# A change to a kernel

A Trainium2 kernel in Tile. Each change is traced through the code before it is run; then its result is given, and at the end why.

## The inputs

From the reference program:

~~~python
D_MODEL = 2048
BATCH = 1
SEQ = 256
DEPTH = 1
HEAD_DIM = 128
N_HEADS_MOBA = 8
N_HEADS_SB = 8
D_MOBA = N_HEADS_MOBA * HEAD_DIM
D_SB = N_HEADS_SB * HEAD_DIM
D_MIX = D_MOBA + D_SB
D_QKV = 3 * D_MIX
D_FF = 4 * D_MODEL
MOBA_BLOCK = 256
MOBA_TOPK = 3
MOBA_Q_CHUNK = 16
SB_Q_BLOCK = 128
ROPE_THETA = 500000.0
ROPE_DIMS = HEAD_DIM // 4
EPS = 1e-6
NEG = -1e30
kernel_name = "hymba_moba_stickbreaking_sqrelu_block"
_drawn_inputs = setup_inputs
def setup_inputs(seed: int = 0) -> dict:
    key = jax.random.key(seed)
    ks = jax.random.split(key, 12)
    f32 = jnp.float32
    x = jax.random.normal(ks[0], (BATCH, SEQ, D_MODEL), f32)
    mix_norm_g = 1.0 + 0.02 * jax.random.normal(ks[1], (DEPTH, D_MODEL), f32)
    w_in = jax.random.normal(ks[2], (DEPTH, D_MODEL, D_QKV), f32) * D_MODEL ** -0.5
    moba_out_g = 1.0 + 0.02 * jax.random.normal(ks[3], (DEPTH, D_MOBA), f32)
    sb_out_g = 1.0 + 0.02 * jax.random.normal(ks[4], (DEPTH, D_SB), f32)
    w_out = jax.random.normal(ks[5], (DEPTH, D_MIX, D_MODEL), f32) * D_MIX ** -0.5
    mlp_norm_g = 1.0 + 0.02 * jax.random.normal(ks[6], (DEPTH, D_MODEL), f32)
    w_up = jax.random.normal(ks[7], (DEPTH, D_MODEL, D_FF), f32) * D_MODEL ** -0.5
    w_down = jax.random.normal(ks[8], (DEPTH, D_FF, D_MODEL), f32) * D_FF ** -0.5
    final_norm_g = 1.0 + 0.02 * jax.random.normal(ks[9], (D_MODEL,), f32)
    return {"x": x, "mix_norm_g": mix_norm_g, "w_in": w_in, "moba_out_g": moba_out_g,
            "sb_out_g": sb_out_g, "w_out": w_out, "mlp_norm_g": mlp_norm_g,
            "w_up": w_up, "w_down": w_down, "final_norm_g": final_norm_g}
def setup_inputs(seed=0):
    import zlib
    import numpy as np
    out = dict(_drawn_inputs(seed))
    spreads = {}
    factors = {'moba_out_g': 5.659, 'sb_out_g': 5.394, 'mlp_norm_g': 3.699, 'final_norm_g': 2.786}
    for name, (base, spread) in spreads.items():
        noise = np.random.default_rng([zlib.crc32(name.encode()), seed]).standard_normal(out[name].shape)
        drawn = base * np.exp(spread * noise) if base else spread * noise
        out[name] = __import__('jax').numpy.asarray(drawn.astype(out[name].dtype))
    for name, factor in factors.items():
        out[name] = (out[name] * factor).astype(out[name].dtype)
    return out
~~~

## The kernel

This version passes the check below.

~~~python
from contextlib import ExitStack
import numpy as np
import concourse.bass as bass
import concourse.tile as tile
from concourse import mybir
from concourse._compat import with_exitstack
F32 = mybir.dt.float32
F32R = mybir.dt.float32r
AF = mybir.ActivationFunctionType
ALU = mybir.AluOpType
AX = mybir.AxisListType
P = 128
S = 256
D = 2048
DH = 128
NH = 8
DG = NH * DH
DQKV = 6 * DG
DFF = 4 * D
HALF = 16
THETA = 500000.0
EPS = 1e-6
NEG = -1e30
SCALE = DH ** -0.5
KI = 4
CW = 512
def shape_constants():
    inv = (THETA ** (-np.arange(HALF, dtype=np.float32) / HALF)).astype(np.float32)
    ang = np.arange(S, dtype=np.float32)[None, :] * inv[:, None]
    c, s = np.cos(ang, dtype=np.float32), np.sin(ang, dtype=np.float32)
    out = np.zeros((P, 2 * S + 3 * P), np.float32)
    out[:2 * HALF, :S] = np.concatenate([c, c])
    out[:2 * HALF, S:2 * S] = np.concatenate([-s, s])
    diag = np.where(np.arange(P)[None, :] <= np.arange(P)[:, None], 0.0, NEG)
    out[:, 2 * S:2 * S + P] = diag
    out[:, 2 * S + 2 * P:] = diag
    return out
@with_exitstack
def layer(ctx: ExitStack, tc, x, mix_g, w_in, moba_g, sb_g, w_out, mlp_g, w_up, w_down, fin_g,
          consts, out):
    nc = tc.nc
    pool = lambda name, bufs=1, **k: ctx.enter_context(tc.tile_pool(name=name, bufs=bufs, **k))
    cp = pool("cp")
    rawp = pool("rawp", 3)
    hlp = pool("hlp", 3)
    acc = pool("acc", 6, space=bass.MemoryType.PSUM)
    att = pool("att", 2, space=bass.MemoryType.PSUM)
    ctx.enter_context(tc.manual_schedule())
    xs = cp.tile([P, 2, D], F32, name="xs")
    for t in range(2):
        nc.sync.dma_start(xs[:, t, :], x[t * P:(t + 1) * P, :])
    grow = cp.tile([3 * HALF, P], F32, name="grow")
    nc.scalar.dma_start(grow[0:16], mix_g.rearrange("(k p) -> k p", p=P))
    nc.scalar.dma_start(grow[16:32], mlp_g.rearrange("(k p) -> k p", p=P))
    nc.scalar.dma_start(grow[32:40], moba_g.rearrange("(k p) -> k p", p=P))
    nc.scalar.dma_start(grow[40:48], sb_g.rearrange("(k p) -> k p", p=P))
    cst = cp.tile([P, 2 * S + 3 * P], F32, name="cst")
    nc.scalar.dma_start(cst, consts)
    cosr, sinr, dmask = cst[:32, :S], cst[:32, S:2 * S], cst[:, 2 * S:]
    ident = cp.tile([P, P], F32, name="ident")
    ones = cp.tile([P, P], F32, name="ones")
    nc.gpsimd.memset(ones, 1.0)
    nc.gpsimd.affine_select(out=ident, in_=ones, pattern=[[-1, P]], compare_op=ALU.is_equal,
                            fill=0.0, base=0, channel_multiplier=1)
    mhalf = cp.tile([P, 2], F32, name="mhalf")
    nc.gpsimd.memset(mhalf, -0.5)
    onesw = cp.tile([P, S], F32, name="onesw")
    nc.gpsimd.memset(onesw, 1.0)
    items = []
    for h in range(2):
        for kind in ("q", "v", "k"):
            base = 3 * DG + {"q": 0, "k": 1, "v": 2}[kind] * DG + h * CW
            items += [("b" + kind, h, j, w_in, j * KI * P, base) for j in range(4)]
    for h in range(2):
        for kind in ("q", "v", "k"):
            base = {"q": 0, "k": 1, "v": 2}[kind] * DG + h * CW
            items += [("a" + kind, h, j, w_in, j * KI * P, base) for j in range(4)]
    for g in (1, 0):
        for c in range(4):
            items += [("o", (g, c), j, w_out, g * DG + j * KI * P, c * CW) for j in range(2)]
    for hf in range(2):
        for c in range(8):
            items += [("u", (hf, c), j, w_up, j * KI * P, hf * 4096 + c * CW) for j in range(4)]
        for c in range(4):
            items += [("d", (hf, c), j, w_down, hf * 4096 + j * KI * P, c * CW) for j in range(8)]
    raws, parts = {}, {}
    def fetch(i):
        if i >= len(items):
            return
        _, _, _, w, k0, c0 = items[i]
        raw = rawp.tile([P, KI, CW], F32, name="raw")
        raws[i] = raw
        nc.sync.dma_start(raw, w[k0:k0 + KI * P, c0:c0 + CW].rearrange("(k p) c -> p k c", p=P))
    def split(i):
        if i >= len(items):
            return
        raw = raws.pop(i)
        wh = hlp.tile([P, KI, CW], F32R, name="wh")
        wl = hlp.tile([P, KI, CW], F32R, name="wl")
        step = 1 if i == 0 else KI
        for k in range(0, KI, step):
            s = slice(k, k + step)
            nc.scalar.activation(wh[:, s], raw[:, s], AF.Copy)
            nc.vector.tensor_sub(wl[:, s], raw[:, s], wh[:, s].bitcast(F32))
        parts[i] = (wh, wl)
    def rms_scale(r, ss, n):
        nc.vector.tensor_scalar(r, ss, 1.0 / n, EPS, op0=ALU.mult, op1=ALU.add)
        nc.gpsimd.tensor_tensor(r, r, mhalf[:, :r.shape[-1]], op=ALU.pow)
    junk = cp.tile([P, CW], F32, name="junk")
    g48 = cp.tile([P, 48], F32, name="g48")
    actT = cp.tile([P, 16, 2 * S], F32R, name="actT")
    def to_columns(src, gcol, kts):
        for k0 in range(0, len(kts), 2):
            ps = att.tile([P, 512], F32, name="att")
            for n, k in enumerate(kts[k0:k0 + 2]):
                for t in range(2):
                    nc.tensor.transpose(ps[:, n * S + t * P:n * S + (t + 1) * P],
                                        src[:, t, k * P:(k + 1) * P], ident)
            for n, k in enumerate(kts[k0:k0 + 2]):
                g = g48[:, gcol + k:gcol + k + 1]
                hi, lo = actT[:, k, 0:S], actT[:, k, S:2 * S]
                nc.scalar.activation(hi, ps[:, n * S:(n + 1) * S], AF.Copy, scale=g)
                nc.vector.scalar_tensor_tensor(lo, ps[:, n * S:(n + 1) * S], g, hi.bitcast(F32),
                                               op0=ALU.mult, op1=ALU.subtract)
    fetch(0)
    fetch(1)
    fetch(2)
    ss1 = cp.tile([P, 2], F32, name="ss1")
    r1 = cp.tile([P, 2], F32, name="r1")
    start = ExitStack()
    hx = start.enter_context(tc.tile_pool(name="hxp", bufs=1)).tile([P, 2, D], F32, name="hx")
    for t in range(2):
        nc.scalar.activation(hx[:, t, :], xs[:, t, :], AF.Square, accum_out=ss1[:, t:t + 1])
        rms_scale(r1[:, t:t + 1], ss1[:, t:t + 1], D)
        nc.vector.tensor_scalar(hx[:, t, :], xs[:, t, :], r1[:, t:t + 1], None, op0=ALU.mult)
    gps = att.tile([P, 512], F32, name="att")
    nc.tensor.transpose(gps[:, :48], grow, ident[:48, :48])
    nc.vector.tensor_copy(g48, gps[:, :48])
    to_columns(hx, 0, list(range(16)))
    start.close()
    split(0)
    split(1)
    def w_stationary(i, ps, j, nj):
        wh, wl = parts.pop(i)
        for m in range(4):
            for k in range(KI):
                kt = j * KI + k
                first, last = j == 0 and k == 0, j == nj - 1 and k == KI - 1
                nc.tensor.matmul(ps[m], wh[:, k, m * P:(m + 1) * P], actT[:, kt, :], start=first, stop=False)
                nc.tensor.matmul(ps[m][:, S:2 * S], wl[:, k, m * P:(m + 1) * P], actT[:, kt, 0:S],
                                 start=False, stop=last)
    def x_stationary(i, ps, j, nj, xT, k0):
        wh, wl = parts.pop(i)
        for t in range(2):
            for k in range(KI):
                kt = k0 + j * KI + k
                first, last = j == 0 and k == 0, j == nj - 1 and k == KI - 1
                hi, lo = xT[:, kt, t * P:(t + 1) * P], xT[:, kt, S + t * P:S + (t + 1) * P]
                nc.tensor.matmul(ps[t], hi, wh[:, k, :], start=first, stop=False)
                nc.tensor.matmul(ps[t], hi, wl[:, k, :], start=False, stop=False)
                nc.tensor.matmul(ps[t], lo, wh[:, k, :], start=False, stop=last)
    LOOK = 2
    hooks = {}
    def at(i, f, *a):
        hooks.setdefault(i, []).append((f, a))
    state = {"i": 0}
    def step(work):
        i = state["i"]
        state["i"] += 1
        fetch(i + 3)
        split(i + LOOK)
        work(i)
        for f, a in hooks.pop(i, []):
            f(*a)
    with ExitStack() as phase:
        qkvp = phase.enter_context(tc.tile_pool(name="qkvp", bufs=2))
        aw = phase.enter_context(tc.tile_pool(name="aw", bufs=2))
        op = phase.enter_context(tc.tile_pool(name="op", bufs=1))
        oT = op.tile([P, 16, 2 * S], F32R, name="oT")
        osq = op.tile([P, 2, S], F32, name="osq")
        nc.gpsimd.memset(osq, 0.0)
        rg = op.tile([P, 2, 2], F32, name="rg")
        def qk_out(dst, ps, m, rope):
            low = aw.tile([P, S], F32, name="low")
            nc.scalar.copy(low, ps[:, S:2 * S])
            nc.vector.tensor_add(dst[:, m, :], ps[:, 0:S], low)
            if rope:
                rot = aw.tile([32, 2, S], F32, name="rot", bufs=1)
                nc.vector.stream_shuffle(rot[:, 0], dst[:32, m, :], [(r + HALF) % 32 for r in range(32)])
                nc.vector.tensor_mul(rot[:, 0], rot[:, 0], sinr)
                nc.vector.tensor_mul(rot[:, 1], dst[:32, m, :], cosr)
                nc.vector.tensor_add(dst[:32, m, :], rot[:, 0], rot[:, 1])
        def scores(qT, kT, m):
            ps = att.tile([P, 512], F32, name="att")
            nc.tensor.matmul(ps[:, 0:P], qT[:, m, 0:P], kT[:, m, 0:P], start=True, stop=True)
            nc.tensor.matmul(ps[:, P:3 * P], qT[:, m, P:S], kT[:, m, :], start=True, stop=True)
            return ps
        def probs_sb(qT, kT, m, box):
            ps = scores(qT, kT, m)
            a = aw.tile([P, 3 * P], F32, name="prob", bufs=4)
            s = aw.tile([P, 3 * P], F32, name="stay")
            c = aw.tile([P, 3 * P], F32, name="cum")
            nc.scalar.activation(a, ps[:, :3 * P], AF.Sigmoid, scale=SCALE)
            nc.scalar.activation(s, ps[:, :3 * P], AF.Sigmoid, scale=-SCALE)
            for b in (0, 2):
                blk = slice(b * P, (b + 1) * P)
                nc.gpsimd.affine_select(out=a[:, blk], in_=a[:, blk], pattern=[[-1, P]], compare_op=ALU.is_gt,
                                        fill=0.0, base=0, channel_multiplier=1)
                nc.gpsimd.affine_select(out=s[:, blk], in_=s[:, blk], pattern=[[-1, P]], compare_op=ALU.is_gt,
                                        fill=1.0, base=0, channel_multiplier=1)
            for lo, hi in ((0, P), (P, 3 * P)):
                nc.vector.tensor_tensor_scan(c[:, lo:hi][:, ::-1], s[:, lo:hi][:, ::-1], onesw[:, :hi - lo], 1.0,
                                             op0=ALU.mult, op1=ALU.mult)
            n = 3 * P - 1
            nc.vector.tensor_mul(a[:, :n], a[:, :n], c[:, 1:])
            box[m] = a
        def probs_moba(qT, kT, m, box):
            ps = scores(qT, kT, m)
            a = aw.tile([P, 3 * P], F32, name="prob", bufs=4)
            st = aw.tile([P, 4], F32, name="st")
            nc.vector.scalar_tensor_tensor(a, ps[:, :3 * P], SCALE, dmask, op0=ALU.mult, op1=ALU.add)
            for t, (lo, hi) in enumerate(((0, P), (P, 3 * P))):
                nc.vector.tensor_reduce(st[:, t:t + 1], a[:, lo:hi], axis=AX.X, op=ALU.max, negate=True)
                nc.scalar.activation(a[:, lo:hi], a[:, lo:hi], AF.Exp, bias=st[:, t:t + 1],
                                     accum_out=st[:, 2 + t:3 + t])
            nc.vector.reciprocal(st[:, 2:4], st[:, 2:4])
            for t, (lo, hi) in enumerate(((0, P), (P, 3 * P))):
                nc.vector.tensor_scalar(a[:, lo:hi], a[:, lo:hi], st[:, 2 + t:3 + t], None, op0=ALU.mult)
            box[m] = a
        def turn(m, box, tbox):
            a = box.pop(m)
            ps = att.tile([P, 512], F32, name="att")
            for b in range(3):
                nc.tensor.transpose(ps[:, b * P:(b + 1) * P], a[:, b * P:(b + 1) * P], ident)
            aT = aw.tile([P, 3 * P], F32, name="aT")
            nc.scalar.copy(aT, ps[:, :3 * P])
            tbox[m] = aT
        def values(g, h, m, vs, tbox):
            aT = tbox.pop(m)
            e = g * NH + h * 4 + m
            col = slice(m * P, (m + 1) * P)
            ps = att.tile([P, 512], F32, name="att")
            nc.tensor.matmul(ps[:, :S], vs[:, 0, col], aT[:, :S], start=True, stop=False)
            nc.tensor.matmul(ps[:, P:S], vs[:, 1, col], aT[:, S:3 * P], start=False, stop=True)
            gain = g48[:, 32 + e:33 + e]
            hi, lo = oT[:, e, 0:S], oT[:, e, S:2 * S]
            sq = aw.tile([P, S], F32, name="sq")
            nc.scalar.activation(hi, ps[:, :S], AF.Copy, scale=gain)
            nc.vector.scalar_tensor_tensor(lo, ps[:, :S], gain, hi.bitcast(F32), op0=ALU.mult, op1=ALU.subtract)
            nc.scalar.activation(sq, ps[:, :S], AF.Square)
            nc.gpsimd.tensor_add(osq[:, g, :], osq[:, g, :], sq)
        def group_scale(g):
            ps = att.tile([P, 512], F32, name="att")
            for t in range(2):
                nc.tensor.matmul(ps[:, t:t + 1], osq[:, g, t * P:(t + 1) * P], ones[:, 0:1], start=True, stop=True)
            nc.vector.tensor_copy(rg[:, g, :], ps[:, 0:2])
            rms_scale(rg[:, g, :], rg[:, g, :], DG)
        for gi, (g, h) in enumerate(((1, 0), (1, 1), (0, 0), (0, 1))):
            rope = g == 0
            qT = qkvp.tile([P, 4, S], F32, name="qT")
            kT = qkvp.tile([P, 4, S], F32, name="kT")
            vs = qkvp.tile([P, 2, CW], F32, name="vs")
            for kind in "qvk":
                ps = [acc.tile([P, 512], F32, name="acc") for _ in range(2 if kind == "v" else 4)]
                for j in range(4):
                    if kind == "v":
                        step(lambda i: x_stationary(i, ps, j, 4, actT, 0))
                    else:
                        step(lambda i: w_stationary(i, ps, j, 4))
                if kind == "v":
                    nc.scalar.copy(vs[:, 0, :], ps[0])
                    nc.vector.tensor_copy(vs[:, 1, :], ps[1])
                else:
                    for m in range(4):
                        qk_out(qT if kind == "q" else kT, ps[m], m, rope)
            box, tbox = {}, {}
            i0 = state["i"]
            gap = 1 if gi == 3 else 2
            probs = probs_moba if g == 0 else probs_sb
            for m in range(4):
                at(i0 + gap * m, probs, qT, kT, m, box)
                at(i0 + gap * m + gap, turn, m, box, tbox)
                at(i0 + gap * m + 2 * gap, values, g, h, m, vs, tbox)
            if h == 1:
                at(i0 + gap * 3 + 2 * gap + 1, group_scale, g)
        ssx = op.tile([P, 2, 4], F32, name="ssx")
        for g in (1, 0):
            for c in range(4):
                ps = [acc.tile([P, 512], F32, name="acc") for _ in range(2)]
                for j in range(2):
                    step(lambda i: x_stationary(i, ps, j, 2, oT, g * NH))
                cs = slice(c * CW, (c + 1) * CW)
                for t in range(2):
                    nc.vector.scalar_tensor_tensor(xs[:, t, cs], ps[t], rg[:, g, t:t + 1], xs[:, t, cs],
                                                   op0=ALU.mult, op1=ALU.add)
                    if g == 0:
                        nc.scalar.activation(junk[:, :CW], xs[:, t, cs], AF.Square, accum_out=ssx[:, t, c:c + 1])
                if g == 0:
                    to_columns(xs, 16, list(range(4 * c, 4 * c + 4)))
        r2 = cp.tile([P, 2], F32, name="r2")
        nc.vector.tensor_reduce(r2, ssx, axis=AX.X, op=ALU.add)
        nc.vector.tensor_scalar(r2, r2, 1.0 / D, EPS, op0=ALU.mult, op1=ALU.add)
        nc.vector.reciprocal(r2, r2)
    mp = pool("mp")
    mw = pool("mw", 3)
    fgb = mp.tile([P, D], F32, name="fgb")
    nc.scalar.dma_start(fgb, fin_g.rearrange("(o d) -> o d", o=1).to_broadcast([P, D]))
    uT = mp.tile([P, 32, 2 * S], F32R, name="uT")
    ssf = mp.tile([P, 2, 4], F32, name="ssf")
    rf = mp.tile([P, 2], F32, name="rf")
    def up_out(ps, f):
        low = mw.tile([P, S], F32, name="ulow")
        u = mw.tile([P, S], F32, name="u")
        hi, lo = uT[:, f, 0:S], uT[:, f, S:2 * S]
        nc.scalar.copy(low, ps[:, S:2 * S])
        nc.vector.tensor_add(u, ps[:, 0:S], low)
        nc.vector.scalar_tensor_tensor(u, u, 0.0, u, op0=ALU.max, op1=ALU.mult)
        nc.scalar.activation(hi, u, AF.Copy)
        nc.gpsimd.tensor_sub(lo, u, hi.bitcast(F32))
    for hf in range(2):
        for c in range(8):
            ps = [acc.tile([P, 512], F32, name="acc") for _ in range(4)]
            for j in range(4):
                step(lambda i: w_stationary(i, ps, j, 4))
            for m in range(4):
                up_out(ps[m], c * 4 + m)
        for c in range(4):
            ps = [acc.tile([P, 512], F32, name="acc") for _ in range(2)]
            for j in range(8):
                step(lambda i: x_stationary(i, ps, j, 8, uT, 0))
            cs = slice(c * CW, (c + 1) * CW)
            for t in range(2):
                nc.vector.scalar_tensor_tensor(xs[:, t, cs], ps[t], r2[:, t:t + 1], xs[:, t, cs],
                                               op0=ALU.mult, op1=ALU.add)
                if hf == 1:
                    nc.scalar.activation(junk[:, :CW], xs[:, t, cs], AF.Square, accum_out=ssf[:, t, c:c + 1])
                    nc.vector.tensor_mul(xs[:, t, cs], xs[:, t, cs], fgb[:, cs])
    nc.vector.tensor_reduce(rf, ssf, axis=AX.X, op=ALU.add)
    rms_scale(rf, rf, D)
    nc.vector.tensor_scalar(xs[:, 0, :], xs[:, 0, :], rf[:, 0:1], None, op0=ALU.mult)
    nc.sync.dma_start(out[0:P, :], xs[:, 0, :])
    nc.scalar.activation(xs[:, 1, :], xs[:, 1, :], AF.Copy, scale=rf[:, 1:2])
    nc.scalar.dma_start(out[P:2 * P, :], xs[:, 1, :])
_INS = ["x", "mix_norm_g", "w_in", "moba_out_g", "sb_out_g", "w_out", "mlp_norm_g", "w_up", "w_down",
        "final_norm_g"]
def kernel(**inputs):
    import concourse.bacc as _bacc
    from concourse.bass_utils import run_bass_kernel_spmd as _run
    nc = _bacc.Bacc("TRN2", target_bir_lowering=False, num_devices=1)
    arrays, args = {}, []
    for name in _INS:
        a = np.asarray(inputs[name])
        a = np.ascontiguousarray(a[0] if name != "final_norm_g" else a)
        arrays[f"in_{name}"] = a
    arrays["in_consts"] = shape_constants()
    for name, a in arrays.items():
        args.append(nc.dram_tensor(name, a.shape, mybir.dt.from_np(a.dtype), kind="ExternalInput").ap())
    o = nc.dram_tensor("out_0", (S, D), F32, kind="ExternalOutput").ap()
    with tile.TileContext(nc) as tc:
        layer(tc, *args, o)
    r = _run(nc, [arrays], core_ids=[0])
    return r.results[0]["out_0"].reshape(1, S, D)
~~~

## The check

Each version is built for the chip and then run in the instruction-level simulator with its race detector on. The run must end, and the outputs must be finite and agree with the reference within bounds. A version can fail by a data race, a semaphore race, a deadlock, NaN or inf, wrong values, a read of memory that it has not written, or a refusal by the build. The simulator fills memory that was never written with NaN and refuses most reads of bytes that still belong to an earlier tile. Tile gives a tile its slot at its first write; tiles of one tag take their slots in the order in which the code first writes them, while other ready work may be reordered; a deadlock over slots is found when the kernel is built.

## Change 1, to the kernel above

~~~diff
--- before.py
+++ after.py
@@ -47,25 +47,21 @@
     att = pool("att", 2, space=bass.MemoryType.PSUM)
     ctx.enter_context(tc.manual_schedule())
     xs = cp.tile([P, 2, D], F32, name="xs")
-    for t in range(2):
-        nc.sync.dma_start(xs[:, t, :], x[t * P:(t + 1) * P, :])
-    grow = cp.tile([3 * HALF, P], F32, name="grow")
-    nc.scalar.dma_start(grow[0:16], mix_g.rearrange("(k p) -> k p", p=P))
-    nc.scalar.dma_start(grow[16:32], mlp_g.rearrange("(k p) -> k p", p=P))
-    nc.scalar.dma_start(grow[32:40], moba_g.rearrange("(k p) -> k p", p=P))
-    nc.scalar.dma_start(grow[40:48], sb_g.rearrange("(k p) -> k p", p=P))
+    xv = x.rearrange("(t p) d -> p t d", p=P)
+    grow = cp.tile([2 * HALF, P], F32, name="grow")
+    gmix = cp.tile([HALF, P], F32, name="gmix")
     cst = cp.tile([P, 2 * S + 3 * P], F32, name="cst")
-    nc.scalar.dma_start(cst, consts)
     cosr, sinr, dmask = cst[:32, :S], cst[:32, S:2 * S], cst[:, 2 * S:]
+    def load_x(c):
+        nc.sync.dma_start(xs[:, :, c * CW:(c + 1) * CW], xv[:, :, c * CW:(c + 1) * CW])
     ident = cp.tile([P, P], F32, name="ident")
-    ones = cp.tile([P, P], F32, name="ones")
-    nc.gpsimd.memset(ones, 1.0)
+    onesw = cp.tile([P, S], F32, name="onesw")
+    nc.gpsimd.memset(onesw, 1.0)
+    ones = onesw[:, :P]
     nc.gpsimd.affine_select(out=ident, in_=ones, pattern=[[-1, P]], compare_op=ALU.is_equal,
                             fill=0.0, base=0, channel_multiplier=1)
     mhalf = cp.tile([P, 2], F32, name="mhalf")
     nc.gpsimd.memset(mhalf, -0.5)
-    onesw = cp.tile([P, S], F32, name="onesw")
-    nc.gpsimd.memset(onesw, 1.0)
     items = []
     for h in range(2):
         for kind in ("q", "v", "k"):
@@ -76,8 +72,8 @@
             base = {"q": 0, "k": 1, "v": 2}[kind] * DG + h * CW
             items += [("a" + kind, h, j, w_in, j * KI * P, base) for j in range(4)]
     for g in (1, 0):
-        for c in range(4):
-            items += [("o", (g, c), j, w_out, g * DG + j * KI * P, c * CW) for j in range(2)]
+        for c in (0, 2):
+            items += [("o", (g, n), j, w_out, g * DG + j * KI * P, n * CW) for j in range(2) for n in (c, c + 1)]
     for hf in range(2):
         for c in range(8):
             items += [("u", (hf, c), j, w_up, j * KI * P, hf * 4096 + c * CW) for j in range(4)]
@@ -90,95 +86,144 @@
         _, _, _, w, k0, c0 = items[i]
         raw = rawp.tile([P, KI, CW], F32, name="raw")
         raws[i] = raw
-        nc.sync.dma_start(raw, w[k0:k0 + KI * P, c0:c0 + CW].rearrange("(k p) c -> p k c", p=P))
-    def split(i):
+        src = w[k0:k0 + KI * P, c0:c0 + CW].rearrange("(k p) c -> p k c", p=P)
+        step = 1 if i == 0 else KI
+        for k in range(0, KI, step):
+            nc.sync.dma_start(raw[:, k:k + step], src[:, k:k + step])
+    def split_hi(i, ks=slice(0, KI)):
         if i >= len(items):
             return
-        raw = raws.pop(i)
-        wh = hlp.tile([P, KI, CW], F32R, name="wh")
-        wl = hlp.tile([P, KI, CW], F32R, name="wl")
-        step = 1 if i == 0 else KI
+        if i not in parts:
+            parts[i] = (hlp.tile([P, KI, CW], F32R, name="wh"), hlp.tile([P, KI, CW], F32R, name="wl"))
+        nc.scalar.activation(parts[i][0][:, ks], raws[i][:, ks], AF.Copy)
+    def split_lo(i, ks=slice(0, KI)):
+        if i >= len(items):
+            return
+        wh, wl = parts[i]
+        nc.vector.tensor_sub(wl[:, ks], raws[i][:, ks], wh[:, ks].bitcast(F32))
+    def split(i, step=KI):
         for k in range(0, KI, step):
-            s = slice(k, k + step)
-            nc.scalar.activation(wh[:, s], raw[:, s], AF.Copy)
-            nc.vector.tensor_sub(wl[:, s], raw[:, s], wh[:, s].bitcast(F32))
-        parts[i] = (wh, wl)
+            split_hi(i, slice(k, k + step))
+            split_lo(i, slice(k, k + step))
     def rms_scale(r, ss, n):
         nc.vector.tensor_scalar(r, ss, 1.0 / n, EPS, op0=ALU.mult, op1=ALU.add)
         nc.gpsimd.tensor_tensor(r, r, mhalf[:, :r.shape[-1]], op=ALU.pow)
     junk = cp.tile([P, CW], F32, name="junk")
     g48 = cp.tile([P, 48], F32, name="g48")
     actT = cp.tile([P, 16, 2 * S], F32R, name="actT")
-    def to_columns(src, gcol, kts):
-        for k0 in range(0, len(kts), 2):
-            ps = att.tile([P, 512], F32, name="att")
-            for n, k in enumerate(kts[k0:k0 + 2]):
-                for t in range(2):
-                    nc.tensor.transpose(ps[:, n * S + t * P:n * S + (t + 1) * P],
-                                        src[:, t, k * P:(k + 1) * P], ident)
-            for n, k in enumerate(kts[k0:k0 + 2]):
-                g = g48[:, gcol + k:gcol + k + 1]
-                hi, lo = actT[:, k, 0:S], actT[:, k, S:2 * S]
-                nc.scalar.activation(hi, ps[:, n * S:(n + 1) * S], AF.Copy, scale=g)
-                nc.vector.scalar_tensor_tensor(lo, ps[:, n * S:(n + 1) * S], g, hi.bitcast(F32),
-                                               op0=ALU.mult, op1=ALU.subtract)
-    fetch(0)
-    fetch(1)
-    fetch(2)
-    ss1 = cp.tile([P, 2], F32, name="ss1")
+    def to_columns(src, gcol, kts, bank=None, between=None):
+        ps = [(bank or att).tile([P, 512], F32, name="acc" if bank else "att") for _ in range(2)]
+        for n, k in enumerate(kts):
+            for t in range(2):
+                c = n // 2 * S + t * P
+                nc.tensor.transpose(ps[n % 2][:, c:c + P], src[:, t, k * P:(k + 1) * P], ident)
+        for n, k in enumerate(kts):
+            g = g48[:, gcol + k:gcol + k + 1]
+            src_ps = ps[n % 2][:, n // 2 * S:(n // 2 + 1) * S]
+            hi, lo = actT[:, k, 0:S], actT[:, k, S:2 * S]
+            nc.scalar.activation(hi, src_ps, AF.Copy, scale=g)
+            nc.vector.scalar_tensor_tensor(lo, src_ps, g, hi.bitcast(F32), op0=ALU.mult, op1=ALU.subtract)
+            if between and n == 1:
+                between()
+    load_x(0)
+    nc.scalar.dma_start(gmix, mix_g.rearrange("(k p) -> k p", p=P))
+    for i in range(3):
+        fetch(i)
+        load_x(i + 1)
+    ss1 = cp.tile([P, 2, 4], F32, name="ss1")
     r1 = cp.tile([P, 2], F32, name="r1")
-    start = ExitStack()
-    hx = start.enter_context(tc.tile_pool(name="hxp", bufs=1)).tile([P, 2, D], F32, name="hx")
-    for t in range(2):
-        nc.scalar.activation(hx[:, t, :], xs[:, t, :], AF.Square, accum_out=ss1[:, t:t + 1])
-        rms_scale(r1[:, t:t + 1], ss1[:, t:t + 1], D)
-        nc.vector.tensor_scalar(hx[:, t, :], xs[:, t, :], r1[:, t:t + 1], None, op0=ALU.mult)
+    r1b = cp.tile([P, S], F32, name="r1b")
+    def x_piece(c, bank=None, between=None):
+        to_columns(xs, 0, list(range(4 * c, 4 * c + 4)), bank, between)
+    def x_square(c):
+        for t in range(2):
+            nc.scalar.activation(junk, xs[:, t, c * CW:(c + 1) * CW], AF.Square, accum_out=ss1[:, t, c:c + 1])
+    def x_scale():
+        nc.vector.tensor_reduce(r1, ss1, axis=AX.X, op=ALU.add)
+        rms_scale(r1, r1, D)
+        ps = att.tile([P, 512], F32, name="att")
+        for t in range(2):
+            nc.vector.tensor_scalar(junk[:, t * P:(t + 1) * P], ident, r1[:, t:t + 1], None, op0=ALU.mult)
+            nc.tensor.matmul(ps[:, t * P:(t + 1) * P], ones, junk[:, t * P:(t + 1) * P], start=True, stop=True)
+        nc.scalar.copy(r1b, ps[:, :S])
     gps = att.tile([P, 512], F32, name="att")
-    nc.tensor.transpose(gps[:, :48], grow, ident[:48, :48])
-    nc.vector.tensor_copy(g48, gps[:, :48])
-    to_columns(hx, 0, list(range(16)))
-    start.close()
-    split(0)
-    split(1)
-    def w_stationary(i, ps, j, nj):
+    nc.tensor.transpose(gps[:, :16], gmix, ident[:16, :16])
+    nc.vector.tensor_copy(g48[:, :16], gps[:, :16])
+    x_piece(0, None, lambda: split(0, 1))
+    x_piece(1, acc)
+    split(1, 2)
+    def small_operands():
+        nc.scalar.dma_start(grow[0:16], mlp_g.rearrange("(k p) -> k p", p=P))
+        nc.scalar.dma_start(grow[16:24], moba_g.rearrange("(k p) -> k p", p=P))
+        nc.scalar.dma_start(grow[24:32], sb_g.rearrange("(k p) -> k p", p=P))
+        nc.scalar.dma_start(cst, consts)
+    def gains():
+        ps = att.tile([P, 512], F32, name="att")
+        nc.tensor.transpose(ps[:, :32], grow, ident[:32, :32])
+        nc.vector.tensor_copy(g48[:, 16:48], ps[:, :32])
+    def w_stationary(i, ps, j, nj, done):
         wh, wl = parts.pop(i)
-        for m in range(4):
-            for k in range(KI):
-                kt = j * KI + k
-                first, last = j == 0 and k == 0, j == nj - 1 and k == KI - 1
-                nc.tensor.matmul(ps[m], wh[:, k, m * P:(m + 1) * P], actT[:, kt, :], start=first, stop=False)
-                nc.tensor.matmul(ps[m][:, S:2 * S], wl[:, k, m * P:(m + 1) * P], actT[:, kt, 0:S],
-                                 start=False, stop=last)
-    def x_stationary(i, ps, j, nj, xT, k0):
-        wh, wl = parts.pop(i)
+        mk = [(m, k) for m in range(4) for k in range(KI)]
+        if i == 0:
+            mk = [(m, k) for k in range(KI) for m in range(4)]
+        for n, (m, k) in enumerate(mk):
+            kt = j * KI + k
+            first, last = j == 0 and k == 0, j == nj - 1 and k == KI - 1
+            nc.tensor.matmul(ps[m], wh[:, k, m * P:(m + 1) * P], actT[:, kt, :], start=first, stop=False)
+            nc.tensor.matmul(ps[m][:, S:2 * S], wl[:, k, m * P:(m + 1) * P], actT[:, kt, 0:S],
+                             start=False, stop=last)
+            if last:
+                done(m)
+            if n == 7:
+                yield
+    def x_part(i, ps, j, nj, xT, k0, t, done):
+        wh, wl = parts[i]
+        for k in range(KI):
+            kt = k0 + j * KI + k
+            first, last = j == 0 and k == 0, j == nj - 1 and k == KI - 1
+            hi, lo = xT[:, kt, t * P:(t + 1) * P], xT[:, kt, S + t * P:S + (t + 1) * P]
+            nc.tensor.matmul(ps[t], hi, wh[:, k, :], start=first, stop=False)
+            nc.tensor.matmul(ps[t], hi, wl[:, k, :], start=False, stop=False)
+            nc.tensor.matmul(ps[t], lo, wh[:, k, :], start=False, stop=last)
+        if last:
+            done(t)
+    def x_stationary(i, ps, j, nj, xT, k0, done):
         for t in range(2):
-            for k in range(KI):
-                kt = k0 + j * KI + k
-                first, last = j == 0 and k == 0, j == nj - 1 and k == KI - 1
-                hi, lo = xT[:, kt, t * P:(t + 1) * P], xT[:, kt, S + t * P:S + (t + 1) * P]
-                nc.tensor.matmul(ps[t], hi, wh[:, k, :], start=first, stop=False)
-                nc.tensor.matmul(ps[t], hi, wl[:, k, :], start=False, stop=False)
-                nc.tensor.matmul(ps[t], lo, wh[:, k, :], start=False, stop=last)
+            x_part(i, ps, j, nj, xT, k0, t, done)
+            if t == 0:
+                yield
+        parts.pop(i)
     LOOK = 2
     hooks = {}
-    def at(i, f, *a):
-        hooks.setdefault(i, []).append((f, a))
+    def at(slot, f, *a):
+        hooks.setdefault(slot, []).append((f, a))
+    def run_hooks(slot):
+        for f, a in hooks.pop(slot, []):
+            f(*a)
     state = {"i": 0}
     def step(work):
         i = state["i"]
         state["i"] += 1
         fetch(i + 3)
-        split(i + LOOK)
-        work(i)
-        for f, a in hooks.pop(i, []):
-            f(*a)
+        split_hi(i + LOOK)
+        for _ in work(i):
+            run_hooks(2 * i)
+            split_lo(i + LOOK)
+            del raws[i]
+        run_hooks(2 * i + 1)
+    for c in range(2):
+        at(2 * c, x_piece, c + 2)
+    at(2, small_operands)
+    for c in range(4):
+        at(5 + 2 * c, x_square, c)
+    at(10, gains)
+    at(14, x_scale)
     with ExitStack() as phase:
         qkvp = phase.enter_context(tc.tile_pool(name="qkvp", bufs=2))
         aw = phase.enter_context(tc.tile_pool(name="aw", bufs=2))
         op = phase.enter_context(tc.tile_pool(name="op", bufs=1))
         oT = op.tile([P, 16, 2 * S], F32R, name="oT")
-        osq = op.tile([P, 2, S], F32, name="osq")
-        nc.gpsimd.memset(osq, 0.0)
+        osq = op.tile([P, S], F32, name="osq")
         rg = op.tile([P, 2, 2], F32, name="rg")
         def qk_out(dst, ps, m, rope):
             low = aw.tile([P, S], F32, name="low")
@@ -190,6 +235,8 @@
                 nc.vector.tensor_mul(rot[:, 0], rot[:, 0], sinr)
                 nc.vector.tensor_mul(rot[:, 1], dst[:32, m, :], cosr)
                 nc.vector.tensor_add(dst[:32, m, :], rot[:, 0], rot[:, 1])
+        def qk_scale(dst, m):
+            nc.gpsimd.tensor_mul(dst[:, m, :], dst[:, m, :], r1b)
         def scores(qT, kT, m):
             ps = att.tile([P, 512], F32, name="att")
             nc.tensor.matmul(ps[:, 0:P], qT[:, m, 0:P], kT[:, m, 0:P], start=True, stop=True)
@@ -244,15 +291,17 @@
             nc.tensor.matmul(ps[:, P:S], vs[:, 1, col], aT[:, S:3 * P], start=False, stop=True)
             gain = g48[:, 32 + e:33 + e]
             hi, lo = oT[:, e, 0:S], oT[:, e, S:2 * S]
-            sq = aw.tile([P, S], F32, name="sq")
+            fresh = h == 0 and m == 0
+            sq = osq if fresh else aw.tile([P, S], F32, name="sq")
             nc.scalar.activation(hi, ps[:, :S], AF.Copy, scale=gain)
             nc.vector.scalar_tensor_tensor(lo, ps[:, :S], gain, hi.bitcast(F32), op0=ALU.mult, op1=ALU.subtract)
             nc.scalar.activation(sq, ps[:, :S], AF.Square)
-            nc.gpsimd.tensor_add(osq[:, g, :], osq[:, g, :], sq)
+            if not fresh:
+                nc.gpsimd.tensor_add(osq, osq, sq)
         def group_scale(g):
             ps = att.tile([P, 512], F32, name="att")
             for t in range(2):
-                nc.tensor.matmul(ps[:, t:t + 1], osq[:, g, t * P:(t + 1) * P], ones[:, 0:1], start=True, stop=True)
+                nc.tensor.matmul(ps[:, t:t + 1], osq[:, t * P:(t + 1) * P], ones[:, 0:1], start=True, stop=True)
             nc.vector.tensor_copy(rg[:, g, :], ps[:, 0:2])
             rms_scale(rg[:, g, :], rg[:, g, :], DG)
         for gi, (g, h) in enumerate(((1, 0), (1, 1), (0, 0), (0, 1))):
@@ -260,43 +309,51 @@
             qT = qkvp.tile([P, 4, S], F32, name="qT")
             kT = qkvp.tile([P, 4, S], F32, name="kT")
             vs = qkvp.tile([P, 2, CW], F32, name="vs")
+            def v_out(t):
+                if t == 0:
+                    nc.scalar.activation(vs[:, 0, :], ps[0], AF.Copy, scale=r1[:, 0:1])
+                else:
+                    nc.vector.tensor_scalar(vs[:, 1, :], ps[1], r1[:, 1:2], None, op0=ALU.mult)
+            def head_out(kind, m):
+                dst = qT if kind == "q" else kT
+                qk_out(dst, ps[m], m, rope)
+                if gi == 0 and kind == "q":
+                    at(18 + 2 * m, qk_scale, dst, m)
+                else:
+                    qk_scale(dst, m)
             for kind in "qvk":
                 ps = [acc.tile([P, 512], F32, name="acc") for _ in range(2 if kind == "v" else 4)]
                 for j in range(4):
                     if kind == "v":
-                        step(lambda i: x_stationary(i, ps, j, 4, actT, 0))
+                        step(lambda i: x_stationary(i, ps, j, 4, actT, 0, v_out))
                     else:
-                        step(lambda i: w_stationary(i, ps, j, 4))
-                if kind == "v":
-                    nc.scalar.copy(vs[:, 0, :], ps[0])
-                    nc.vector.tensor_copy(vs[:, 1, :], ps[1])
-                else:
-                    for m in range(4):
-                        qk_out(qT if kind == "q" else kT, ps[m], m, rope)
+                        step(lambda i: w_stationary(i, ps, j, 4, lambda m: head_out(kind, m)))
             box, tbox = {}, {}
-            i0 = state["i"]
-            gap = 1 if gi == 3 else 2
+            i0 = 2 * state["i"]
+            gap, d1, d2 = (3, 4, 5) if gi == 3 else (4, 5, 7)
             probs = probs_moba if g == 0 else probs_sb
             for m in range(4):
-                at(i0 + gap * m, probs, qT, kT, m, box)
-                at(i0 + gap * m + gap, turn, m, box, tbox)
-                at(i0 + gap * m + 2 * gap, values, g, h, m, vs, tbox)
+                at(i0 + 2 + gap * m, probs, qT, kT, m, box)
+                at(i0 + 2 + gap * m + d1, turn, m, box, tbox)
+                at(i0 + 2 + gap * m + d2, values, g, h, m, vs, tbox)
             if h == 1:
-                at(i0 + gap * 3 + 2 * gap + 1, group_scale, g)
+                at(i0 + 2 + gap * 3 + d2 + 2, group_scale, g)
         ssx = op.tile([P, 2, 4], F32, name="ssx")
+        def o_out(g, c, ps, t):
+            cs = slice(c * CW, (c + 1) * CW)
+            nc.vector.scalar_tensor_tensor(xs[:, t, cs], ps[t], rg[:, g, t:t + 1], xs[:, t, cs],
+                                           op0=ALU.mult, op1=ALU.add)
+            if g == 0:
+                nc.scalar.activation(junk[:, :CW], xs[:, t, cs], AF.Square, accum_out=ssx[:, t, c:c + 1])
         for g in (1, 0):
-            for c in range(4):
-                ps = [acc.tile([P, 512], F32, name="acc") for _ in range(2)]
+            for c in (0, 2):
+                ps = [[acc.tile([P, 512], F32, name="acc") for _ in range(2)] for _ in range(2)]
                 for j in range(2):
-                    step(lambda i: x_stationary(i, ps, j, 2, oT, g * NH))
-                cs = slice(c * CW, (c + 1) * CW)
-                for t in range(2):
-                    nc.vector.scalar_tensor_tensor(xs[:, t, cs], ps[t], rg[:, g, t:t + 1], xs[:, t, cs],
-                                                   op0=ALU.mult, op1=ALU.add)
-                    if g == 0:
-                        nc.scalar.activation(junk[:, :CW], xs[:, t, cs], AF.Square, accum_out=ssx[:, t, c:c + 1])
-                if g == 0:
-                    to_columns(xs, 16, list(range(4 * c, 4 * c + 4)))
+                    for n in range(2):
+                        step(lambda i: x_stationary(i, ps[n], j, 2, oT, g * NH,
+                                                    lambda t: o_out(g, c + n, ps[n], t)))
+                        if g == 0 and j == 1:
+                            at(2 * state["i"], to_columns, xs, 16, list(range(4 * (c + n), 4 * (c + n) + 4)))
         r2 = cp.tile([P, 2], F32, name="r2")
         nc.vector.tensor_reduce(r2, ssx, axis=AX.X, op=ALU.add)
         nc.vector.tensor_scalar(r2, r2, 1.0 / D, EPS, op0=ALU.mult, op1=ALU.add)
@@ -304,7 +361,9 @@
     mp = pool("mp")
     mw = pool("mw", 3)
     fgb = mp.tile([P, D], F32, name="fgb")
-    nc.scalar.dma_start(fgb, fin_g.rearrange("(o d) -> o d", o=1).to_broadcast([P, D]))
+    def load_fgb():
+        nc.scalar.dma_start(fgb, fin_g.rearrange("(o d) -> o d", o=1).to_broadcast([P, D]))
+    at(2 * state["i"] + 16, load_fgb)
     uT = mp.tile([P, 32, 2 * S], F32R, name="uT")
     ssf = mp.tile([P, 2, 4], F32, name="ssf")
     rf = mp.tile([P, 2], F32, name="rf")
@@ -317,30 +376,48 @@
         nc.vector.scalar_tensor_tensor(u, u, 0.0, u, op0=ALU.max, op1=ALU.mult)
         nc.scalar.activation(hi, u, AF.Copy)
         nc.gpsimd.tensor_sub(lo, u, hi.bitcast(F32))
+    def d_out(hf, c, ps, t):
+        cs = slice(c * CW, (c + 1) * CW)
+        nc.vector.scalar_tensor_tensor(xs[:, t, cs], ps[t], r2[:, t:t + 1], xs[:, t, cs],
+                                       op0=ALU.mult, op1=ALU.add)
+        if hf == 1:
+            nc.scalar.activation(junk[:, :CW], xs[:, t, cs], AF.Square, accum_out=ssf[:, t, c:c + 1])
+            if c < 3:
+                nc.vector.tensor_mul(xs[:, t, cs], xs[:, t, cs], fgb[:, cs])
+            if c == 2:
+                nc.vector.tensor_reduce(rf[:, t:t + 1], ssf[:, t, :3], axis=AX.X, op=ALU.add)
+                nc.vector.tensor_scalar(rf[:, t:t + 1], rf[:, t:t + 1], 1.0 / D, EPS, op0=ALU.mult, op1=ALU.add)
+            if c == 3:
+                finish(t)
+    def finish(t):
+        r = rf[:, t:t + 1]
+        nc.vector.scalar_tensor_tensor(r, ssf[:, t, 3:4], 1.0 / D, r, op0=ALU.mult, op1=ALU.add)
+        nc.gpsimd.tensor_tensor(r, r, mhalf[:, :1], op=ALU.pow)
+        for c in range(4):
+            cs = slice(c * CW, (c + 1) * CW)
+            o = xs[:, t, cs]
+            if c % 2:
+                if c == 3:
+                    nc.vector.scalar_tensor_tensor(o, o, r, fgb[:, cs], op0=ALU.mult, op1=ALU.mult)
+                else:
+                    nc.scalar.activation(o, o, AF.Copy, scale=r)
+                nc.scalar.dma_start(out[t * P:(t + 1) * P, cs], o)
+            else:
+                nc.vector.tensor_scalar(o, o, r, None, op0=ALU.mult)
+                nc.sync.dma_start(out[t * P:(t + 1) * P, cs], o)
     for hf in range(2):
         for c in range(8):
             ps = [acc.tile([P, 512], F32, name="acc") for _ in range(4)]
             for j in range(4):
-                step(lambda i: w_stationary(i, ps, j, 4))
-            for m in range(4):
-                up_out(ps[m], c * 4 + m)
+                step(lambda i: w_stationary(i, ps, j, 4, lambda m: up_out(ps[m], c * 4 + m)))
         for c in range(4):
             ps = [acc.tile([P, 512], F32, name="acc") for _ in range(2)]
-            for j in range(8):
-                step(lambda i: x_stationary(i, ps, j, 8, uT, 0))
-            cs = slice(c * CW, (c + 1) * CW)
-            for t in range(2):
-                nc.vector.scalar_tensor_tensor(xs[:, t, cs], ps[t], r2[:, t:t + 1], xs[:, t, cs],
-                                               op0=ALU.mult, op1=ALU.add)
-                if hf == 1:
-                    nc.scalar.activation(junk[:, :CW], xs[:, t, cs], AF.Square, accum_out=ssf[:, t, c:c + 1])
-                    nc.vector.tensor_mul(xs[:, t, cs], xs[:, t, cs], fgb[:, cs])
-    nc.vector.tensor_reduce(rf, ssf, axis=AX.X, op=ALU.add)
-    rms_scale(rf, rf, D)
-    nc.vector.tensor_scalar(xs[:, 0, :], xs[:, 0, :], rf[:, 0:1], None, op0=ALU.mult)
-    nc.sync.dma_start(out[0:P, :], xs[:, 0, :])
-    nc.scalar.activation(xs[:, 1, :], xs[:, 1, :], AF.Copy, scale=rf[:, 1:2])
-    nc.scalar.dma_start(out[P:2 * P, :], xs[:, 1, :])
+            tail = 2 if hf == 1 and c == 3 else 0
+            for j in range(8 - tail):
+                step(lambda i: x_stationary(i, ps, j, 8, uT, 0, lambda t: d_out(hf, c, ps, t)))
+    for t in range(2):
+        for j in range(8 - tail, 8):
+            x_part(len(items) - 8 + j, ps, j, 8, uT, 0, t, lambda t: d_out(hf, c, ps, t))
 _INS = ["x", "mix_norm_g", "w_in", "moba_out_g", "sb_out_g", "w_out", "mlp_norm_g", "w_up", "w_down",
         "final_norm_g"]
 def kernel(**inputs):
~~~

### Trace

1. Diff by hunk.
   - Loads: `xs` arrives in four column pieces through `xv`; `grow` shrinks to 32 rows; `gmix` is new; `ones` becomes a view of `onesw`.
   - Items: `o` items are interleaved in pairs of columns.
   - `fetch` slices item 0. `split` divides into `split_hi` (ScalarE) and `split_lo` (VectorE), and raws are deleted in `step`.
   - `to_columns` takes four k-tiles over two PSUM tiles, tag `att` or `acc`.
   - The start norm moves out of `hx`: raw x is transposed, and `r1`/`r1b` are applied to q, k and v later. `x_square`, `x_scale`, `small_operands` and `gains` become hooks.
   - `w_stationary`/`x_stationary` become generators with one yield and a `done` callback; hook slots are `2*i` (middle) and `2*i+1` (end).
   - `osq` is one [128, 256] tile; `v_out`, `head_out`, `qk_scale`, `o_out`, `d_out` and `finish` are callbacks; the last two down items run through `x_part` directly.

2. Loads. `xv[:, :, c*CW:(c+1)*CW]` puts partition p first, then t, then 512 contiguous columns, matching `xs`. `load_x(0)` plus `load_x(i + 1)` for i = 0..2 gives c = 0..3, so all of `xs` is written. `ones = onesw[:, :P]` follows its memset. The first hunk closes.

3. Does the new gain layout keep its columns? `gmix` transposes into `g48[:, :16]`; `grow` holds mlp in rows 0..15, moba in 16..23, sb in 24..31, landing in `g48[:, 16:48]` as 16..31, 32..39, 40..47. `values` reads `32 + e` with e = g*8+h*4+m, so sb (g=1) begins at 40. This agrees with the earlier layout. `gains` sits at slot 10 (middle of step 5), after `small_operands` at slot 2; the first `values` comes much later.

4. Raw ring, 3 slots. Items 0..2 are fetched up front. Step 0 runs `fetch(3)`, whose slot held raw 0; its last readers are in `split(0, 1)`, already emitted. At step i, `fetch(i+3)` reuses raw i, whose `split_lo(i)` was emitted in step i-2. `del raws[i]` removes a key present since its fetch. For hlp, `split_hi(i+2)` reuses the slot of item i-1, whose matmuls were emitted in step i-1. No cyclic need appears.

5. `actT` timing. Step 0 reads k-tiles 0..3 (`x_piece(0)`), step 1 reads 4..7 (`x_piece(1, acc)`), both emitted before step 0. `x_piece(2)` is at slot 0 and `x_piece(3)` at slot 2; steps 2 and 3 read 8..11 and 12..15. The order holds. PSUM: one `acc` pair for the piece plus four q tiles makes six slots, the pool's size.

6. Question: who writes `r1` before its first reader? The writer is `x_scale`, which starts `nc.vector.tensor_reduce(r1, ss1, ...)`; it is registered by `at(14, x_scale)`. Slot 14 is `2 * i` for i = 7, the middle hook of step 7. Its inputs come from `x_square` at slots 5, 7, 9, 11, so `ss1` is full by the end of step 5.

7. The readers. In the first group, kinds run `"qvk"` with four steps each: q is i = 0..3, v is i = 4..7, k is i = 8..11. Step 7 is therefore j = 3 of v, the last trip of `x_stationary(i, ps, j, 4, actT, 0, v_out)`.

8. Step 7 by hand.
   - `fetch(10)`, then `split_hi(9)`.
   - `for _ in work(i)` advances the generator to its first yield. That runs `x_part(i, ps, j, nj, xT, k0, t, done)` with t = 0. At k = 3, `last = j == nj - 1 and k == KI - 1` is True, so `if last: done(t)` calls `v_out(0)` inside `x_part`.
   - `v_out(0)` emits `nc.scalar.activation(vs[:, 0, :], ps[0], AF.Copy, scale=r1[:, 0:1])`.
   - Only then comes `if t == 0: yield`, and `run_hooks(14)` emits `x_scale`, the first write of `r1`.
   - The generator resumes for t = 1 and `v_out(1)` reads `r1[:, 1:2]`, now written.

9. Could some earlier line write `r1`? `r1 = cp.tile([P, 2], F32, name="r1")` only declares it, and the removed start loop, which called `rms_scale(r1[:, t:t + 1], ...)`, was the former early writer. No memset of `r1` exists. Could the scheduler move `x_scale` ahead? Dependencies follow emission order: the activation is a read traced first and `tensor_reduce` a later write, so the reduce is held behind the read, not before it. The read in step 8 therefore meets bytes no instruction has written; the tile has not even had its first write, which is when it gets a slot. It is certain, independent of timing.

10. Is `r1b` hit the same way? For gi = 0 the q callbacks in step 3 defer `qk_scale` to slots 18, 20, 22, 24 (steps 9..12), after slot 14. Key callbacks run in step 11, also after. Scores begin at i0 + 2 = 26. Only `v_out(0)` of the first group precedes the writer.

11. Remaining hooks. `osq`: `group_scale(1)` is at 48 + 2 + 12 + 7 + 2 = 71, and the overwriting fresh `values` of g = 0 is at 72 + 2 + 7 = 81, so it does not destroy the sum early. In the last group i0 = 96, the m = 3 `values` is at 96 + 2 + 9 + 5 = 112 (middle of step 56) and writes e = 7, first read by j = 1 at step 58. `group_scale(0)` at 114 precedes `o_out` in step 58.

12. Output phase. The last `to_columns` is registered for the middle of the first up step and writes k-tiles 12..15, read three steps later at j = 3. PSUM holds four `acc` tiles per `o` pair, within six. Each accumulation group keeps its own tile and one `start` at j = 0, consistent with the Trainium skill's PSUM page on clearing written-bits over a whole bank.

13. Tail. The last stepped item is len-3, so `split_hi` and `split_lo` reach len-1 and both `parts` remain. `x_part` runs j = 6, 7 for t = 0, then t = 1, and `done` fires at j = 7. In `finish`, `rf` holds the first three pieces from c = 2 before the fourth is added. Nothing fails here.

14. Weighing: one fault, met on every schedule: `v_out(0)` in step 7 uses `r1[:, 0:1]` as its scale before `x_scale` writes it. The forecast is a read of memory never written. Should the read reach execution unrefused, its NaN fill would spread through `vs`; a refusal while building is the other possible face, but the cause is the unwritten read.

Verdict before the run: it reads memory that it has not written, or goes out of bounds (chance of passing: 4 in 100).

### Result

The version read memory that it had not written, or went out of bounds.

~~~text
RuntimeError: Attempt to read data for sbuf tensor r1_100 (id: 20) accessed memory that's uninitialized
~~~

## Trying a fix

Steps 6 to 9 found this: the message's `r1_100` is the tile `r1`, read by `v_out(0)` in step 7 before slot 14 emits `x_scale`. Slot 12 follows the last `x_square`, at slot 11, and precedes step 7; the other readers come later.

~~~diff
--- before.py
+++ after.py
@@ -218,5 +218,5 @@
         at(5 + 2 * c, x_square, c)
     at(10, gains)
-    at(14, x_scale)
+    at(12, x_scale)
     with ExitStack() as phase:
         qkvp = phase.enter_context(tc.tile_pool(name="qkvp", bufs=2))
~~~

Slot 12 is the middle of step 6: all eight columns of `ss1` are written, and both `v_out` calls now read `r1` after its write. `r1b` still precedes slot 18. `x_scale` takes one `att` tile after `gains` at slot 10 is finished with its own, and `junk` follows the last square, so no ring gains a new need. The remaining risk is a second fault that the early stop hid, in the output phase or the tail. Chance of passing: 90 in 100.

The patched version passed the check.

The passing run confirms that with `x_scale` at slot 12 no unwritten read remains and that no second fault lay behind the first, in the simulator only, as the patched version was not run on a chip. The patch cures the fault and keeps the rest of the change; it gives up only the later place of `x_scale`, one step on. Slot 13, the end of step 6, would also precede `v_out(0)`.

## Why change 1 failed

The deciding rule comes from the check: most reads of memory that nothing has written are refused, this activation's `scale` operand among them, and a hook emitted after the read cannot supply its bytes. Before the change, `rms_scale` in the start loop wrote the scale ahead of any projection.

The fault is not the simulator's alone: by the code, on a chip half of the first group's values would be multiplied by whatever bytes lay in `r1`.

The trace in hindsight. Steps 8 and 9 decided it and hold: the first put the callback before the `yield`, the second ruled out an earlier writer. The counts in step 10 bear out the repair: the `qk_scale` slots 18, 20, 22 and 24 follow slot 12 as they followed slot 14. The result settles the doubt left in step 14: the read was refused as uninitialized. The patched version's pass supports the trace's finding of one fault.

To carry over. When the first write of a tile is moved into a deferred hook, list every reader of the tile in the order of emission, callbacks that fire inside a step included, and check that the hook is emitted before the first of them. Where hooks run at a generator's yield, a callback that fires before that yield comes ahead of the hooks of the same step.
